# A change to a kernel

A Trainium2 kernel in Tile. Each change is traced through the code before it is run; then its result is given, and at the end why.

## The inputs

From the reference program:

~~~python
D_MODEL = 1024
BATCH = 1
SEQ = 512
DEPTH = 2
D_MIX = D_MODEL
N_MIXERS = 4
D_GROUP = D_MIX // N_MIXERS
HEAD_DIM = 64
N_HEADS = D_GROUP // HEAD_DIM
CONF_KERNEL = 31
SHORT_KERNEL = 3
POOL_WINDOWS = (2, 4, 8, 16)
POOL_GROUP = D_GROUP // len(POOL_WINDOWS)
CHUNK = 128
D_FF = 2816
N_IN_PIECES = 8
D_IN = N_IN_PIECES * D_GROUP
FFN_RESIDUAL = 0.5
EPS = 1e-6
kernel_name = "hybrid_macaron_parallel_conv_pool_gmlp"
_first_inputs = setup_inputs
_narrow_inputs = setup_inputs
~~~

The reference program's inputs, by name, type and shape:

~~~text
x: float32 [1, 512, 1024]
ffn1_norm: float32 [2, 1024]
ffn1_w1: float32 [2, 1024, 2816]
ffn1_w3: float32 [2, 1024, 2816]
ffn1_w2: float32 [2, 2816, 1024]
mix_norm: float32 [2, 1024]
w_in: float32 [2, 1024, 2048]
conf_conv_w: float32 [2, 31, 256]
conf_conv_b: float32 [2, 256]
conf_ln_g: float32 [2, 256]
conf_ln_b: float32 [2, 256]
sconv_w: float32 [2, 3, 256]
pool_w: float32 [2, 4, 64, 64]
pool_scale: float32 [2, 256]
gmlp_ln_g: float32 [2, 256]
gmlp_ln_b: float32 [2, 256]
gmlp_w_s: float32 [2, 4, 128, 128]
gmlp_b_s: float32 [2, 4, 128]
w_out: float32 [2, 1024, 1024]
ffn2_norm: float32 [2, 1024]
ffn2_w1: float32 [2, 1024, 2816]
ffn2_w3: float32 [2, 1024, 2816]
ffn2_w2: float32 [2, 2816, 1024]
final_norm: float32 [1024]
~~~

## The kernel

This version passes the check below.

~~~python
from contextlib import ExitStack
import numpy as np
import concourse.bass as bass
import concourse.tile as tile
from concourse import mybir
from concourse._compat import with_exitstack
from concourse.masks import make_identity
F32 = mybir.dt.float32
F32R = mybir.dt.float32r
AF = mybir.ActivationFunctionType
ALU = mybir.AluOpType
P = 128
T = 512
D = 1024
KD = D // P
DFF = 2816
KF = DFF // P
KH = KF // 2
DEPTH = 2
EPS = 1e-6
TAPS = 31
NB = T // P
WARM = 24
SUB = [(0, 2), (2, 2), (4, 2), (6, 2), (8, 2), (10, 1)]
MIX_ORDER = (4, 5, 2, 3, 6, 7)
C_CW = 0
C_CB = C_CW + 2 * TAPS
C_CG = C_CB + 2
C_CBB = C_CG + 2
C_SW = C_CBB + 2
C_PS = C_SW + 6
C_LAYER = C_PS + 2
C_IW = DEPTH * C_LAYER
C_R16 = C_IW + 2
C_ALL = C_R16 + 32
@with_exitstack
def trunk(ctx: ExitStack, tc: tile.TileContext, x, par, gains, tab, w13, w2, wi, wg, wo, out):
    nc = tc.nc
    V, S, G, PE = nc.vector, nc.scalar, nc.gpsimd, nc.tensor
    const = ctx.enter_context(tc.tile_pool(name="const", bufs=1))
    acts = ctx.enter_context(tc.tile_pool(name="acts", bufs=1))
    wts = ctx.enter_context(tc.tile_pool(name="wts", bufs=3))
    tmp = ctx.enter_context(tc.tile_pool(name="tmp", bufs=2))
    small = ctx.enter_context(tc.tile_pool(name="small", bufs=2))
    psm = ctx.enter_context(tc.tile_pool(name="psm", bufs=8, space=bass.MemoryType.PSUM))
    mean_w = const.tile([P, P], F32, name="mean_w")
    V.memset(mean_w, 1.0 / 256.0)
    ones = const.tile([P, 4], F32, name="ones")
    V.memset(ones, 1.0)
    expo = const.tile([P, 4], F32, name="expo")
    V.memset(expo, -0.5)
    warm = const.tile([P, 4], F32, name="warm")
    S.activation(warm, ones, AF.Silu)
    xt = [acts.tile([P, D], F32, name=f"x{b}", tag=f"x{b}") for b in range(NB)]
    def load_gain(i):
        g = tmp.tile([P, D], F32, tag="gain", name=f"gain{i}", bufs=1)
        nc.sync.dma_start(g, gains[i])
        return g
    for b in (2, 3):
        nc.sync.dma_start(xt[b], x[b])
    first_gain = load_gain(0)
    ident = const.tile([P, P], F32, name="ident")
    make_identity(nc, ident)
    def bank(name, shape=(P, T)):
        return psm.tile(list(shape), F32, tag="ps", name=name)
    def load(src, shape, name):
        raw = wts.tile(list(shape), F32, tag="raw", name=f"raw_{name}", bufs=6)
        nc.sync.dma_start(raw, src)
        return raw
    def split_w(raw, shape, name, pool=None, tags=("whi", "wlo")):
        pool = pool or wts
        hi = pool.tile(list(shape), F32R, tag=tags[0], name=f"whi_{name}")
        S.copy(hi, raw)
        lo = pool.tile(list(shape), F32R, tag=tags[1], name=f"wlo_{name}")
        V.tensor_tensor(lo, raw, hi.bitcast(F32), ALU.subtract)
        return hi, lo
    def load_w(src, ncol, name):
        return split_w(load(src, (P, ncol), name), (P, ncol), name)
    def mm3(ps, sh, sl, mh, ml, first, last, more=False):
        PE.matmul(ps, sh, mh, start=first, stop=False, skip_group_check=more)
        PE.matmul(ps, sh, ml, start=False, stop=False, skip_group_check=more)
        PE.matmul(ps, sl, mh, start=False, stop=last, skip_group_check=more)
    def rsqrt(v, n, name):
        y = small.tile([P, n], F32, tag=f"ry{n}", name=f"ry_{name}", bufs=4)
        G.tensor_tensor(y, v, expo[:, 0:n], ALU.pow)
        return y
    class Norm:
        def __init__(self, name, index):
            self.name, self.index = name, index
            self.quarters = index % 3 != 1
            self.ss, self.y, self.xn = {}, {}, {}
            self.gain = None
            self.op = {}
            self.t = {}
        def square(self, b, c):
            with tc.high_priority(offset=400):
                if b not in self.ss:
                    self.ss[b] = small.tile([P, 2], F32, tag="ss", name=f"ss_{self.name}{b}", bufs=4)
                sq = tmp.tile([P, T], F32, tag="sq", name=f"sq_{self.name}{b}{c}", bufs=1)
                S.activation(
                    sq, xt[b][:, c * T : (c + 1) * T], AF.Square, scale=1.0 / 32.0,
                    accum_out=self.ss[b][:, c : c + 1],
                )
        def root(self, b):
            with tc.high_priority(offset=400):
                if self.gain is None:
                    self.gain = first_gain if self.index == 0 else load_gain(self.index)
                v = small.tile([P, 1], F32, tag="nv", name=f"nv_{self.name}{b}", bufs=4)
                ss = self.ss[b]
                V.tensor_scalar(v, ss[:, 0:1], ss[:, 1:2], EPS, ALU.add, ALU.add)
                self.y[b] = rsqrt(v, 1, f"{self.name}{b}")
        def scale(self, b):
            if b not in self.y:
                self.root(b)
            with tc.high_priority(offset=400):
                xn = tmp.tile([P, D], F32, tag="xn", name=f"xn_{self.name}{b}")
                V.scalar_tensor_tensor(xn, xt[b], self.y[b], self.gain, ALU.mult, ALU.mult)
                self.xn[b] = xn
        def turned(self, b, q):
            ps = bank(f"pt_{self.name}{b}{q}", (P, 4, P))
            for k in range(4):
                c = (4 * q + k) * P
                PE.transpose(ps[:, k], self.xn[b][:, c : c + P], ident)
            return ps
        def operand(self, key, tag):
            t = acts.tile([P, 2, 4, 256], F32R, tag=tag, name=f"{key}_{self.name}")
            self.op[key] = t[:, 0], t[:, 1]
            return self.op[key]
        def sum_tile(self, key, j):
            self.t[key] = acts.tile([P, 4, 256], F32, tag=f"SU{j}", name=f"{key}f_{self.name}")
            return self.t[key]
        def turn(self, b):
            if not self.quarters:
                with tc.high_priority(offset=400):
                    if "h0" not in self.op:
                        for q in range(2):
                            for e, p in enumerate("hl"):
                                self.op[f"{p}{q}"] = acts.tile(
                                    [P, 4, T], F32R, tag=f"q{2 * q + e}", name=f"g{p}{q}_{self.name}"
                                )
                    s = slice(b * P, (b + 1) * P)
                    for q in range(2):
                        ps = self.turned(b, q)
                        hi, lo = self.op[f"h{q}"], self.op[f"l{q}"]
                        S.copy(hi[:, :, s], ps)
                        V.tensor_tensor(lo[:, :, s], ps, hi[:, :, s].bitcast(F32), ALU.subtract)
                return
            r = b // 2
            s = slice(b % 2 * P, (b % 2 + 1) * P)
            n = f"B{{}}{r + 1}"
            if n.format(1) not in self.op:
                if r == 1:
                    self.operand("B12", "q3")
                    self.operand("B22", "q2")
                    self.sum_tile("B12", 0)
                    self.sum_tile("B22", 1)
                else:
                    self.operand("B11", "q0")
                    self.operand("B21", "q4")
                    self.sum_tile("T4", 3)
            ps = []
            with tc.high_priority(offset=400):
                for q in range(2):
                    ps.append(self.turned(b, q))
                    hi, lo = self.op[n.format(q + 1)]
                    S.copy(hi[:, :, s], ps[q])
                    V.tensor_tensor(lo[:, :, s], ps[q], hi[:, :, s].bitcast(F32), ALU.subtract)
            t = self.t
            if r == 1:
                S.copy(t["B12"][:, :, s], ps[0])
                S.copy(t["B22"][:, :, s], ps[1])
            else:
                t1, t2, t4 = t["B12"][:, :, s], t["B22"][:, :, s], t["T4"][:, :, s]
                V.tensor_tensor(t1, ps[0], t1, ALU.subtract)
                V.scalar_tensor_tensor(t2, t1, -1.0, t2, ALU.mult, ALU.subtract)
                V.scalar_tensor_tensor(t4, t2, -1.0, ps[1], ALU.mult, ALU.subtract)
        def third(self):
            V.tensor_tensor(self.sum_tile("T3", 2), self.t["B22"], self.t["B12"], ALU.subtract)
            self.split("T3", "T3", "q6")
        def split(self, key, of, tag):
            hi, lo = self.operand(key, tag)
            S.copy(hi, self.t[of])
            V.tensor_tensor(lo, self.t[of], hi.bitcast(F32), ALU.subtract)
        def h(self, k):
            return self.op[f"h{k // 4}"][:, k % 4]
        def l(self, k):
            return self.op[f"l{k // 4}"][:, k % 4]
        def last(self, b):
            self.scale(b)
            nc.sync.dma_start(out[b], self.xn[b])
    HALF = (slice(0, 256), slice(256, 512))
    W = (P, 2, 4, P)
    def quarter_of(f, i, m, k, name):
        return load(w13[f, i, m, k], W, f"{name}{i}{m}{k}")
    def up(f, nrm, turns, name, raw=None):
        a = [
            [acts.tile([P, n, T], F32, tag=f"a{h}{j}", name=f"a{h}{j}_{name}") for j, (_, n) in enumerate(SUB)]
            for h in range(2)
        ]
        s1, s2 = {}, {}
        def sums(j):
            n = SUB[j][1]
            a11, a21 = a[0][j][:, :, HALF[0]], a[0][j][:, :, HALF[1]]
            a22 = a[1][j][:, :, HALF[1]]
            t = acts.tile([P, 2, n, 256], F32, tag=f"SU{j}", name=f"s_{name}{j}")
            s1[j], s2[j] = t[:, 0], t[:, 1]
            V.tensor_tensor(s1[j], a21, a22, ALU.subtract)
            V.tensor_tensor(s2[j], s1[j], a11, ALU.subtract)
            V.tensor_tensor(a21, a11, a21, ALU.subtract)
        i = KH - 1
        if raw is None:
            raw = {(m, k): quarter_of(f, i, m, k, name) for m in range(2) for k in range(2)}
        w = {}
        for n, (m, k) in enumerate(((0, 0), (0, 1), (1, 0), (1, 1))):
            hi = wts.tile(list(W), F32R, tag="whi" if n < 3 else "raw", name=f"whi_{name}{i}{m}{k}", bufs=3 if n < 3 else 6)
            S.copy(hi, raw[m, k])
            lo = wts.tile(list(W), F32R, tag="wlo" if n < 3 else "raw", name=f"wlo_{name}{i}{m}{k}", bufs=3 if n < 3 else 6)
            V.tensor_tensor(lo, raw[m, k], hi.bitcast(F32), ALU.subtract)
            w[m, k] = hi, lo
        ps = {(m, e): bank(f"p{2 * e + 1}_{name}{i}{m}") for m in range(2) for e in range(2)}
        nrm.third()
        for r in (1, 0):
            for m in range(2):
                for n, (x, y) in enumerate(((0, 0), (0, 1), (1, 0))):
                    if (r, m, n) == (1, 1, 1):
                        turns()
                    for e in range(2):
                        for k in range(KD):
                            PE.matmul(
                                ps[m, e][:, HALF[r]], w[m, k // 4][x][:, e, k % 4],
                                nrm.op[f"B{k // 4 + 1}{r + 1}"][y][:, k % 4],
                                start=n == 0 and k == 0, stop=n == 2 and k == KD - 1,
                            )
        for m in range(2):
            sg = tmp.tile([P, T], F32, tag="sg", name=f"sg_{name}{i}{m}", bufs=1)
            S.activation(sg, ps[m, 0], AF.Silu)
            V.tensor_tensor(a[m][-1][:, 0], ps[m, 1], sg, ALU.mult)
        sums(len(SUB) - 1)
        nrm.split("T2", "B22", "q1")
        nrm.split("T1", "B12", "q5")
        nrm.split("T4", "T4", "q3")
        def product(p, wv, key, first, last):
            hi, lo = wv
            g = nrm.op[key]
            for e in range(2):
                for k in range(4):
                    mm3(
                        p[:, e], hi[:, e, k], lo[:, e, k], g[0][:, k], g[1][:, k],
                        first and e == 0 and k == 0, last and k == 3, not first or e == 1,
                    )
        def gate(sg, p1, p3, to, sign):
            S.activation(sg, p1, AF.Silu, scale=sign)
            if sign > 0:
                V.tensor_tensor(to, p3, sg, ALU.mult)
            else:
                V.scalar_tensor_tensor(to, p3, sign, sg, ALU.mult, ALU.mult)
        for i in range(KH - 1):
            j, jj = i // 2, i % 2
            to = {(m, r): a[m][j][:, jj, HALF[r]] for m in range(2) for r in range(2)}
            nm = f"{name}{i}"
            def quarter(m, k, e):
                return load(w13[f, i, m, k], W, f"{nm}{e}")
            a11 = quarter(0, 0, "a")
            p1 = quarter(1, 0, "d")
            G.dma_start(p1, w13[f, i, 1, 1], accum_op=ALU.add)
            a12 = quarter(0, 1, "b")
            a21 = quarter(1, 0, "e")
            G.dma_start(a21, w13[f, i, 0, 0], accum_op=ALU.add)
            a22 = quarter(1, 1, "g")
            def sw(t, m):
                return split_w(t, W, f"{nm}{m}")
            X, Wb, Z = (bank(f"p{x}_{nm}", (P, 2, 256)) for x in "xwz")
            sn = tmp.tile([P, 2, 2, 256], F32, tag="xn", name=f"sn_{nm}")
            s5 = tmp.tile([P, 2, 256], F32, tag="sq", name=f"s5_{nm}", bufs=1)
            product(X, sw(a11, "a"), "B11", True, True)
            S.copy(sn[:, 0], X)
            product(Wb, sw(a12, "b"), "B21", True, True)
            V.tensor_tensor(a11, p1, a11, ALU.add)
            product(X, sw(a11, "c"), "T2", False, True)
            V.tensor_tensor(a12, a11, a12, ALU.add)
            S.copy(sn[:, 1], X)
            V.tensor_tensor(sn[:, 0], Wb, sn[:, 0], ALU.add)
            gate(sn[:, 0, 0], sn[:, 0, 0], sn[:, 0, 1], to[0, 0], 1.0)
            product(Z, sw(p1, "d"), "T1", True, True)
            S.copy(s5, Z)
            product(X, sw(a21, "e"), "T3", False, True)
            V.tensor_tensor(s5, X, s5, ALU.add)
            gate(s5[:, 0], s5[:, 0], s5[:, 1], to[1, 1], -1.0)
            product(Z, sw(a12, "f"), "B22", False, True)
            V.tensor_tensor(sn[:, 1], Z, sn[:, 1], ALU.add)
            gate(sn[:, 1, 0], sn[:, 1, 0], sn[:, 1, 1], to[0, 1], 1.0)
            product(X, sw(a22, "g"), "T4", False, True)
            sg = tmp.tile([P, 256], F32, tag="sg", name=f"sg_{nm}", bufs=1)
            gate(sg, X[:, 0], X[:, 1], to[1, 0], -1.0)
            if jj == 1:
                sums(j)
        return a, s1, s2
    def down(f, a, s1, s2, nxt, name, end=False):
        tt = [acts.tile([P, 4, T], F32, tag=f"q{q}", name=f"tt{q}_{name}") for q in range(3)]
        J = len(SUB)
        last = J - 1
        def tview(j):
            n = SUB[j][1]
            return tt[j // 2][:, (j % 2) * 2 : (j % 2) * 2 + n]
        def piece(r, c, j, m):
            k, n = SUB[j]
            return load(w2[f, r, c, :, k : k + n], (P, n, T), f"{name}{m}{j}")
        def add_on(j, r, c):
            k, n = SUB[j]
            G.dma_start(tview(j), w2[f, r, c, :, k : k + n], accum_op=ALU.add)
        def quarter(r, h, j):
            return a[h][j][:, :, HALF[r]]
        steps = []
        for one, two in ("ab", "de", "cf"):
            steps += [(one, 0), (one, 1)]
            for j in range(J - 2):
                steps += [(two, j), (one, j + 2)]
            steps += [(two, J - 2), (two, J - 1)]
        steps += [("g", j) for j in range(J)]
        raws, av, wv, asplits = {}, {}, {}, []
        def fetch(s):
            if s >= len(steps):
                return
            m, j = steps[s]
            where = {"a": (0, 0), "b": (0, 1), "c": (0, 1), "e": (1, 0), "g": (1, 1)}
            if m in where:
                raws[m, j] = piece(*where[m], j, m)
            if m == "c":
                raws["h", j] = piece(1, 1, j, "h")
        def presum(s):
            if s >= len(steps):
                return
            m, j = steps[s]
            if m == "b":
                V.tensor_tensor(tview(j), raws["a", j], raws["b", j], ALU.add)
            elif m == "c":
                V.tensor_tensor(raws["c", j], raws["c", j], raws["h", j], ALU.add)
            elif m == "f":
                V.tensor_tensor(s2[j], s2[j], quarter(0, 1, j), ALU.add)
        def prepare(s):
            if s >= len(steps):
                return
            m, j = steps[s]
            n = SUB[j][1]
            src = {
                "a": lambda: quarter(0, 0, j), "b": lambda: s1[j], "c": lambda: quarter(1, 0, j),
                "d": lambda: s2[j], "e": lambda: quarter(0, 1, j), "f": lambda: quarter(1, 1, j),
                "g": lambda: s2[j],
            }[m]()
            if s % 2 == 0:
                asplits.append(
                    acts.tile([P, 2, 2, 2 * 256], F32R, tag=f"q{4 + s // 2 % 3}", name=f"as_{name}{m}{j}")
                )
            t = asplits[-1]
            hi, lo = (t[:, s % 2, x, : n * 256].rearrange("p (n t) -> p n t", n=n) for x in range(2))
            raw = tview(j) if m in "bdf" else raws[m, j]
            if s % 4 == 3:
                w = acts.tile([P, 2, n, T], F32R, tag="q3", name=f"w_{name}{m}{j}")
                whi, wlo = w[:, 0], w[:, 1]
            else:
                whi = wts.tile([P, n, T], F32R, tag="whi", name=f"whi_{name}{m}{j}")
                wlo = wts.tile([P, n, T], F32R, tag="wlo", name=f"wlo_{name}{m}{j}")
            S.copy(whi, raw)
            S.copy(hi, src)
            V.tensor_tensor(wlo, raw, whi.bitcast(F32), ALU.subtract)
            V.tensor_tensor(lo, src, hi.bitcast(F32), ALU.subtract)
            av[s], wv[s] = (hi, lo), (whi, wlo)
            if m == "b":
                add_on(j, 1, 1)
            elif m == "d":
                add_on(j, 1, 0)
        banks = {}
        def product(s, tiles=(0, 1)):
            m, j = steps[s]
            x = {"a": "x", "d": "x", "c": "x", "b": "z", "g": "z", "e": "w", "f": "r"}[m]
            if x not in banks:
                banks[x] = [bank(f"p{x}{t}_{name}") for t in range(2)]
            n = SUB[j][1]
            more = m in "dcg"
            for t in tiles:
                ts = slice(t * P, (t + 1) * P)
                for i in range(n):
                    mm3(
                        banks[x][t], av[s][0][:, i, ts], av[s][1][:, i, ts], wv[s][0][:, i], wv[s][1][:, i],
                        not more and j == 0 and i == 0, j == last and i == n - 1, more,
                    )
        def add(r, c, t, x, sign):
            b = 2 * r + t
            xs = xt[b][:, c * T : (c + 1) * T]
            V.scalar_tensor_tensor(xs, banks[x][t], 0.5 * sign, xs, ALU.mult, ALU.add)
        def joins(s):
            m, j = steps[s]
            if (m, j) == ("a", last):
                for t in range(2):
                    add(0, 0, t, "x", 1)
            elif (m, j) == ("d", 0):
                for t in range(2):
                    add(1, 1, t, "z", 1)
            elif (m, j) == ("d", last):
                for t in range(2):
                    add(0, 1, t, "x", -1)
            elif (m, j) == ("c", 2):
                for t in range(2):
                    add(0, 0, t, "w", 1)
            elif (m, j) == ("c", 3):
                for t in range(2):
                    nxt.square(t, 0)
            elif (m, j) == ("c", last):
                for t in range(2):
                    add(1, 1, t, "x", -1)
                for t in range(2):
                    add(1, 0, t, "x", 1)
            elif (m, j) == ("f", last - 1):
                for t in range(2):
                    nxt.square(2 + t, 1)
            elif (m, j) == ("f", last):
                for t in range(2):
                    add(1, 0, t, "r", 1)
                for t in range(2):
                    nxt.square(2 + t, 0)
            elif (m, j) == ("g", 0):
                for t in range(2):
                    nxt.root(2 + t)
            elif (m, j) == ("g", 1):
                for t in range(2):
                    if end:
                        nxt.last(2 + t)
                    else:
                        nxt.scale(2 + t)
        with tc.manual_schedule(engines={mybir.EngineType.DVE, mybir.EngineType.Activation}):
            for s in range(7):
                fetch(s)
            for s in range(2, 5):
                presum(s)
            for s in range(3):
                prepare(s)
            tail = len(steps) - 2
            for s in range(tail):
                fetch(s + 7)
                presum(s + 5)
                prepare(s + 3)
                product(s)
                joins(s)
            if not end:
                for t in range(2):
                    nxt.turn(2 + t)
            for t in range(2):
                for s in (tail, tail + 1):
                    product(s, (t,))
                add(0, 1, t, "z", 1)
                nxt.square(t, 1)
                if t == 0:
                    nxt.root(t)
            for t in range(2):
                if end:
                    nxt.last(t)
                else:
                    nxt.scale(t)
    def ffn(f, nrm, nxt, name, turns, end=False, raw=None):
        down(f, *up(f, nrm, turns, name, raw), nxt, name, end)
    class Scratch:
        def __init__(self, nm):
            self.nm = nm
            self.free = {
                F32: [(f"SU{j}", 2) for j in range(5)] + [("SU5", 1), ("a05", 1), ("a15", 1)]
                + [(f"a{h}{j}", 2) for j in range(3) for h in range(2)],
                F32R: [("q4", 4), ("q5", 4), ("q6", 4), ("a03", 2), ("a13", 2)],
            }
            self.left = {F32: [], F32R: []}
        def __call__(self, name, dt=F32, shape=(P, T)):
            left = self.left[dt]
            if not left:
                tag, n = self.free[dt].pop(0)
                t = acts.tile([P, n, T], dt, tag=tag, name=f"scr_{name}")
                left.extend(t[:, i] for i in range(n))
            flat = left.pop(0)
            if len(shape) == 3:
                flat = flat.rearrange("p (a b) -> p a b", a=shape[1])
            return flat
    def mixers(l, nrm, nxt, turns):
        base = l * C_LAYER
        nm = f"L{l}"
        scratch = Scratch(nm)
        def col(c):
            return pt[:, c : c + 1]
        tg, tw, tp = (scratch(f"tab{i}_{nm}") for i in range(3))
        ws = scratch(f"ws_{nm}", shape=(P, 4, P))
        for i, t in enumerate((tg, tw, tp)):
            nc.sync.dma_start(t, tab[l, i])
        G.affine_select(
            ws, tw.rearrange("p (h t) -> p h t", t=P),
            pattern=[[0, 4], [1, P]], compare_op=ALU.is_ge, fill=0.0, base=0, channel_multiplier=-1,
        )
        def proj_w(mt):
            return load_w(wi[l, mt], D, f"{nm}i{mt}")
        def proj_mm(p, w, c=slice(0, T)):
            for k in range(KD):
                ks = slice(k * P, (k + 1) * P)
                mm3(p[:, c], w[0][:, ks], w[1][:, ks], nrm.h(k)[:, c], nrm.l(k)[:, c], k == 0, k == KD - 1)
        def proj(mt):
            w = proj_w(mt)
            p = bank(f"pi_{nm}{mt}")
            proj_mm(p, w)
            return p
        wgt = []
        for i, home in enumerate(((acts, ("a04", "a14")), (None, ("whi", "wlo")))):
            raw = load(wg[l, :, i * D : (i + 1) * D], (P, D), f"{nm}g{i}")
            wgt.append(split_w(raw, (P, D), f"{nm}g{i}", *home))
        vn = [None, None]
        def values(bp):
            pv = bank(f"pgv_{nm}{bp}", (P, 2, 256))
            for bb in range(2):
                b = 2 * bp + bb
                bs = slice(b * P, (b + 1) * P)
                for k in range(KD):
                    w = wgt[k // 4]
                    c = slice((k % 4) * 256, (k % 4 + 1) * 256)
                    mm3(pv[:, bb, :], nrm.h(k)[:, bs], nrm.l(k)[:, bs], w[0][:, c], w[1][:, c], k == 0, k == KD - 1)
            vt = scratch(f"gv_{nm}{bp}", shape=(P, 2, 256))
            st = small.tile([P, 2, 6], F32, tag="bst", name=f"bst_{nm}{bp}")
            mv = small.tile([P, 2, 2], F32, tag="bmv", name=f"bmv_{nm}{bp}")
            var = small.tile([P, 2], F32, tag="bva", name=f"bva_{nm}{bp}")
            for bb in range(2):
                V.bn_stats(st[:, bb], pv[:, bb])
                V.bn_aggr(mv[:, bb], st[:, bb])
            V.tensor_scalar_add(var, mv[:, :, 1], EPS)
            rs = rsqrt(var, 2, f"gl_{nm}{bp}")
            V.scalar_tensor_tensor(var, mv[:, :, 0], -1.0, rs, ALU.mult, ALU.mult)
            for bb in range(2):
                S.activation(
                    vt[:, bb], pv[:, bb], AF.Identity, bias=var[:, bb : bb + 1], scale=rs[:, bb : bb + 1]
                )
            V.tensor_tensor(vt, vt, tg[:, None, 0:256].broadcast_to([P, 2, 256]), ALU.mult)
            V.tensor_tensor(vt, vt, tg[:, None, 256:512].broadcast_to([P, 2, 256]), ALU.add)
            vn[bp] = vt
        ya = []
        def gated(j, pg, pv):
            g = scratch(f"cg_{nm}{j}")
            S.activation(g, pg, AF.Sigmoid)
            v = scratch(f"cv_{nm}{j}")
            V.tensor_tensor(v, pv, g, ALU.mult)
            ya.append((v, g))
        values(1)
        wgate, wval = proj_w(2), proj_w(0)
        pg, pv = bank(f"pi_{nm}2"), bank(f"pi_{nm}0")
        proj_mm(pg, wgate, HALF[1])
        turns()
        proj_mm(pv, wval, HALF[1])
        proj_mm(pg, wgate, HALF[0])
        proj_mm(pv, wval, HALF[0])
        gated(0, pg, pv)
        pg = proj(3)
        gated(1, pg, proj(1))
        values(0)
        mix = {}
        def pool(j):
            pp = proj(10 + j)
            xp = scratch(f"px_{nm}{j}")
            S.copy(xp, pp)
            bufs = [scratch(f"pw_{nm}{j}{i}") for i in range(2)]
            cur = xp
            for i, w in enumerate((1, 2) if j == 0 else (1, 2, 4, 8)):
                nx = bufs[i % 2]
                if i < (1 if j == 0 else 3):
                    S.copy(nx[:, 0:w], cur[:, 0:w])
                    V.tensor_tensor(nx[:, w:], cur[:, w:], cur[:, : T - w], ALU.add)
                else:
                    S.copy(nx[0:64], cur[0:64])
                    S.copy(nx[64:P, 0:w], cur[64:P, 0:w])
                    V.tensor_tensor(nx[64:P, w:], cur[64:P, w:], cur[64:P, : T - w], ALU.add)
                cur = nx
            d = bufs[0]
            n = slice(0, 16)
            V.tensor_tensor(d[:, n], cur[:, n], pt[:, C_R16 + 16 * j : C_R16 + 16 * j + 16], ALU.mult)
            V.tensor_tensor(d[:, n], d[:, n], xp[:, n], ALU.subtract)
            V.scalar_tensor_tensor(d[:, 16:], cur[:, 16:], col(C_IW + j), xp[:, 16:], ALU.mult, ALU.subtract)
            return d
        def pooled(j, d):
            py = bank(f"py_{nm}{j}")
            PE.matmul(py, tp[:, 256 + j * P : 256 + (j + 1) * P], d, start=True, stop=True)
            hi = scratch(f"yc_{nm}{j}h", F32R)
            S.activation(hi, py, AF.Copy, scale=col(base + C_PS + j))
            lo = scratch(f"yc_{nm}{j}l", F32R)
            V.scalar_tensor_tensor(lo, py, col(base + C_PS + j), hi.bitcast(F32), ALU.mult, ALU.subtract)
            mix[4 + j] = hi, lo
        def split2(t, name):
            hi = scratch(f"{name}h", F32R)
            S.copy(hi, t)
            lo = scratch(f"{name}l", F32R)
            V.tensor_tensor(lo, t, hi.bitcast(F32), ALU.subtract)
            return hi, lo
        def sconv(j, between):
            pc = proj(6 + j)
            c = scratch(f"sc_{nm}{j}")
            S.copy(c, pc)
            px = proj(8 + j)
            between()
            V.tensor_tensor(c, px, c, ALU.mult)
            acc = scratch(f"sa_{nm}{j}")
            for kk in range(3):
                cw = col(base + C_SW + j * 3 + 2 - kk)
                if kk == 0:
                    S.activation(acc, c, AF.Copy, scale=cw)
                else:
                    V.scalar_tensor_tensor(
                        acc[:, kk:], c[:, : T - kk], cw, acc[:, kk:], ALU.mult, ALU.add
                    )
            pb = proj(4 + j)
            V.tensor_tensor(acc, pb, acc, ALU.mult)
            mix[2 + j] = split2(acc, f"yb_{nm}{j}")
        def gating(j):
            pu = proj(12 + j)
            u = scratch(f"gu_{nm}{j}")
            S.copy(u, pu)
            pm = bank(f"pm_{nm}{j}")
            for b in range(NB):
                for hh in range(2):
                    h = 2 * j + hh
                    PE.matmul(
                        pm[hh * 64 : (hh + 1) * 64, b * P : (b + 1) * P],
                        vn[b // 2][:, b % 2, h * 64 : (h + 1) * 64],
                        ws[:, h, :],
                        start=True, stop=True,
                    )
            y = scratch(f"yd_{nm}{j}")
            V.tensor_tensor(
                y.rearrange("p (n t) -> p n t", t=P), pm.rearrange("p (n t) -> p n t", t=P),
                tp[:, None, j * P : (j + 1) * P].broadcast_to([P, NB, P]), ALU.add,
            )
            V.tensor_tensor(y, y, u, ALU.mult)
            mix[6 + j] = split2(y, f"yd_{nm}{j}")
        ds = [pool(j) for j in range(2)]
        for j in range(2):
            sconv(j, lambda: pooled(j, ds[j]))
        for j in range(2):
            gating(j)
        wr, pw = {}, {}
        def fetch(c):
            for i in range(3):
                src = wo[l, c, :, 2 * i : 2 * i + 2]
                raw = load(src, (P, 2, T), f"{nm}o{c}{i}")
                wr[c, i] = split_w(raw, (P, 2, T), f"{nm}o{c}{i}")
        def part(b, c):
            pw[b, c] = bank(f"po_{nm}{b}{c}")
            bs = slice(b * P, (b + 1) * P)
            for i in range(3):
                for e in range(2):
                    hi, lo = mix[MIX_ORDER[2 * i + e]]
                    mm3(
                        pw[b, c], hi[:, bs], lo[:, bs], wr[c, i][0][:, e], wr[c, i][1][:, e],
                        i == 0 and e == 0, False,
                    )
        fetch(0)
        for kk in range(TAPS):
            for j in range(2):
                v, acc = ya[j]
                cw = col(base + C_CW + j * TAPS + TAPS - 1 - kk)
                if kk == 0:
                    S.activation(acc, v, AF.Identity, bias=col(base + C_CB + j), scale=cw)
                else:
                    V.scalar_tensor_tensor(acc[:, kk:], v[:, : T - kk], cw, acc[:, kk:], ALU.mult, ALU.add)
        part(2, 0)
        part(3, 0)
        pmn = bank(f"pmn_{nm}")
        for j in range(2):
            PE.matmul(pmn, mean_w, ya[j][1], start=(j == 0), stop=(j == 1))
        part(0, 0)
        part(1, 0)
        for j in range(2):
            V.tensor_tensor(ya[j][1], ya[j][1], pmn, ALU.subtract)
            S.activation(ya[j][0], ya[j][1], AF.Square)
        pst = bank(f"pst_{nm}")
        for b in range(NB):
            for j in range(2):
                PE.matmul(
                    pst[:, b : b + 1], ya[j][0][:, b * P : (b + 1) * P], ones[:, 0:1],
                    start=(j == 0), stop=(j == 1),
                )
        fetch(1)
        part(2, 1)
        v4 = small.tile([P, NB], F32, tag="rv4", name=f"rv_{nm}")
        V.tensor_scalar(v4, pst[:, 0:NB], 1.0 / 256.0, EPS, ALU.mult, ALU.add)
        rc = rsqrt(v4, NB, f"cl_{nm}")
        pr = bank(f"pr_{nm}")
        for b in range(NB):
            PE.transpose(pr[:, b * P : (b + 1) * P], rc[:, b : b + 1].broadcast_to([P, P]), ident)
        part(3, 1)
        for j in range(2):
            y, sg = ya[j][1], ya[j][0]
            g, b = col(base + C_CG + j), col(base + C_CBB + j)
            V.tensor_tensor(y, y, pr, ALU.mult)
            S.activation(sg, y, AF.Sigmoid, bias=b, scale=g)
            V.tensor_scalar(y, y, g, b, ALU.mult, ALU.add)
            V.tensor_tensor(y, y, sg, ALU.mult)
            mix[j] = split2(y, f"ya_{nm}{j}")
        wah, wal = (acts.tile([P, 2, 2, T], F32R, tag=f"q{e}", name=f"oa{'hl'[e]}_{nm}") for e in range(2))
        for c in range(2):
            raw = load(wo[l, c, :, 6:8], (P, 2, T), f"{nm}oa{c}")
            S.copy(wah[:, c], raw)
            V.tensor_tensor(wal[:, c], raw, wah[:, c].bitcast(F32), ALU.subtract)
        def ending(b, c):
            bs = slice(b * P, (b + 1) * P)
            for e in range(2):
                hi, lo = mix[e]
                mm3(pw[b, c], hi[:, bs], lo[:, bs], wah[:, c, e], wal[:, c, e], False, e == 1)
            with tc.high_priority(offset=400):
                xs = xt[b][:, c * T : (c + 1) * T]
                V.tensor_tensor(xs, pw[b, c], xs, ALU.add)
            nxt.square(b, c)
        part(0, 1)
        for b in (2, 3):
            ending(b, 0)
            ending(b, 1)
            nxt.scale(b)
        part(1, 1)
        for b in (0, 1):
            ending(b, 0)
            nxt.turn(2 + b)
            ending(b, 1)
            nxt.scale(b)
    ctx.enter_context(tc.manual_schedule(engines={mybir.EngineType.PE, mybir.EngineType.Pool}))
    pd = bank("pd")
    def warm_up(n):
        for _ in range(n):
            PE.matmul(pd[:, 0:P], mean_w, mean_w, start=True, stop=True)
    nrm = Norm("n0", 0)
    raw = {}
    with tc.manual_schedule(
        engines={mybir.EngineType.DVE, mybir.EngineType.Activation, mybir.EngineType.SP}
    ):
        for k in range(2):
            raw[0, k] = quarter_of(0, KH - 1, 0, k, "f0a")
        for b in (0, 1):
            nc.sync.dma_start(xt[b], x[b])
        for k in range(2):
            raw[1, k] = quarter_of(0, KH - 1, 1, k, "f0a")
        pt = const.tile([P, C_ALL], F32, name="pt")
        nc.sync.dma_start(pt, par)
        warm_up(WARM)
        for b in (2, 3):
            for c in range(2):
                nrm.square(b, c)
            nrm.scale(b)
        for b in (2, 3):
            nrm.turn(b)
            warm_up(3)
    for b in (0, 1):
        for c in range(2):
            nrm.square(b, c)
        nrm.scale(b)
    for l in range(DEPTH):
        def turns(nrm=nrm):
            for b in (0, 1):
                nrm.turn(b)
        nx = Norm(f"m{l}", 3 * l + 1)
        ffn(2 * l, nrm, nx, f"f{l}a", turns, raw=raw)
        raw = None
        nrm = nx
        def turns(nrm=nrm):
            for b in (0, 1):
                nrm.turn(b)
        nx = Norm(f"b{l}", 3 * l + 2)
        mixers(l, nrm, nx, turns)
        nrm = nx
        def turns(nrm=nrm):
            for b in (0, 1):
                nrm.turn(b)
        nx = Norm(f"a{l + 1}", 3 * l + 3)
        ffn(2 * l + 1, nrm, nx, f"f{l}b", turns, end=l + 1 == DEPTH)
        nrm = nx
def _lay_out(a):
    f = {k: np.asarray(v) for k, v in a.items()}
    L = DEPTH
    def cols(v):
        return v.reshape(-1, P).T
    par = np.zeros((P, C_ALL), np.float32)
    tab = np.zeros((L, 3, P, T), np.float32)
    for l in range(L):
        b = l * C_LAYER
        par[:, b + C_CW : b + C_CW + 2 * TAPS] = (
            f["conf_conv_w"][l].reshape(TAPS, 2, P).transpose(2, 1, 0).reshape(P, -1)
        )
        par[:, b + C_CB : b + C_CB + 2] = cols(f["conf_conv_b"][l])
        par[:, b + C_CG : b + C_CG + 2] = cols(f["conf_ln_g"][l])
        par[:, b + C_CBB : b + C_CBB + 2] = cols(f["conf_ln_b"][l])
        par[:, b + C_SW : b + C_SW + 6] = (
            f["sconv_w"][l].reshape(3, 2, P).transpose(2, 1, 0).reshape(P, -1)
        )
        par[:, b + C_PS : b + C_PS + 2] = cols(f["pool_scale"][l])
        tab[l, 0, :, 0:256] = f["gmlp_ln_g"][l][None]
        tab[l, 0, :, 256:512] = f["gmlp_ln_b"][l][None]
        tab[l, 2, :, 0:256] = (
            np.repeat(f["gmlp_b_s"][l], 64, axis=0).reshape(2, P, P).transpose(1, 0, 2).reshape(P, -1)
        )
        tab[l, 1] = f["gmlp_w_s"][l].transpose(2, 0, 1).reshape(P, -1)
        pw = tab[l, 2, :, 256:512].reshape(P, 2, P)
        for g in range(4):
            r = slice((g % 2) * 64, (g % 2) * 64 + 64)
            pw[r, g // 2, r] = f["pool_w"][l, g]
    for j, (wa, wb) in enumerate(((2, 4), (8, 16))):
        for r, w in ((slice(0, 64), wa), (slice(64, P), wb)):
            par[r, C_IW + j] = 1.0 / w
            par[r, C_R16 + 16 * j : C_R16 + 16 * j + 16] = 1.0 / np.minimum(np.arange(1, 17), w)
    def up(w):
        return w.reshape(2, 4, P, 2, KH, P).transpose(4, 3, 0, 2, 1, 5)
    def tiles(w, m):
        k = w.shape[0] // P
        return w.reshape(k, P, m, P).transpose(2, 1, 0, 3).reshape(m, P, k * P)
    norms, w13, w2 = [], [], []
    for l in range(L):
        norms += [f["ffn1_norm"][l], f["mix_norm"][l], f["ffn2_norm"][l]]
        for n in ("ffn1", "ffn2"):
            w13.append(np.stack([up(f[f"{n}_w1"][l]), up(f[f"{n}_w3"][l])], axis=4))
            w2.append(f[f"{n}_w2"][l].reshape(2, KH, P, 2, T).transpose(0, 3, 2, 1, 4))
    norms.append(f["final_norm"])
    gains = np.stack([np.broadcast_to(v, (P, D)) for v in norms])
    wi = np.stack([tiles(f["w_in"][l][:, : 14 * P], 14) for l in range(L)])
    wg = np.stack(
        [f["w_in"][l][:, 14 * P :].reshape(KD, P, 256).transpose(1, 0, 2).reshape(P, -1) for l in range(L)]
    )
    wt = np.stack([f["w_out"][l].reshape(KD, P, 2, T).transpose(2, 1, 0, 3) for l in range(L)])
    wo = wt[:, :, :, list(MIX_ORDER) + [0, 1]]
    c = np.ascontiguousarray
    return {
        "x": c(f["x"].reshape(NB, P, D)), "par": par, "gains": c(gains), "tab": tab,
        "w13": c(np.stack(w13)), "w2": c(np.stack(w2)), "wi": c(wi), "wg": c(wg), "wo": c(wo),
    }
def kernel(**inputs):
    import concourse.bacc as bacc
    from concourse.bass_utils import run_bass_kernel_spmd
    arrays = _lay_out(inputs)
    nc = bacc.Bacc("TRN2", target_bir_lowering=False, num_devices=1)
    args = [
        nc.dram_tensor(n, a.shape, mybir.dt.from_np(a.dtype), kind="ExternalInput").ap()
        for n, a in arrays.items()
    ]
    args.append(nc.dram_tensor("out", (NB, P, D), F32, kind="ExternalOutput").ap())
    with tile.TileContext(nc) as tc:
        trunk(tc, *args)
    r = run_bass_kernel_spmd(nc, [arrays], core_ids=[0])
    return np.ascontiguousarray(r.results[0]["out"].reshape(1, T, D))
~~~

## The check

Each version is built for the chip and then run in the instruction-level simulator with its race detector on. The run must end, and the outputs must be finite and agree with the reference within bounds. A version can fail by a data race, a semaphore race, a deadlock, NaN or inf, wrong values, a read of memory that it has not written, or a refusal by the build. The simulator fills memory that was never written with NaN and refuses most reads of bytes that still belong to an earlier tile. Tile gives a tile its slot at its first write; tiles of one tag take their slots in the order in which the code first writes them, while other ready work may be reordered; a deadlock over slots is found when the kernel is built. The race detector takes semaphore waits and drains, with what follows from them, as order. Queue order serves between TensorE's matmuls and transposes, except in the row-tile case below; on another engine it does not order a compute instruction's write after an earlier compute instruction's read, whatever the distance. It also counts as data races, when nothing orders them, two engines on one PSUM bank and 32-partition quadrant, reads included; two matmuls from different row tiles of one tiling mode into one bank and quadrant; and two Pool instructions in which different Q7 cores both read or both write the same 16 partitions, the cores being counted from each operand's start partition. A wait on an engine's compute instruction covers its earlier compute instructions. Most reads of SBUF or PSUM bytes last written under another tensor's name are refused, padding included.

## Change 1, to the kernel above

~~~diff
--- before.py
+++ after.py
@@ -89,11 +89,13 @@
             self.name, self.index = name, index
             self.quarters = index % 3 != 1
             self.ss, self.y, self.xn = {}, {}, {}
+            self.order = {}
             self.gain = None
             self.op = {}
             self.t = {}
         def square(self, b, c):
             with tc.high_priority(offset=400):
+                self.order.setdefault(b, []).append(c)
                 if b not in self.ss:
                     self.ss[b] = small.tile([P, 2], F32, tag="ss", name=f"ss_{self.name}{b}", bufs=4)
                 sq = tmp.tile([P, T], F32, tag="sq", name=f"sq_{self.name}{b}{c}", bufs=1)
@@ -106,9 +108,10 @@
                 if self.gain is None:
                     self.gain = first_gain if self.index == 0 else load_gain(self.index)
                 v = small.tile([P, 1], F32, tag="nv", name=f"nv_{self.name}{b}", bufs=4)
-                ss = self.ss[b]
-                V.tensor_scalar(v, ss[:, 0:1], ss[:, 1:2], EPS, ALU.add, ALU.add)
-                self.y[b] = rsqrt(v, 1, f"{self.name}{b}")
+                c0, c1 = self.order[b]
+                G.tensor_scalar(v, self.ss[b][:, c0 : c0 + 1], EPS, None, ALU.add)
+                self.y[b] = small.tile([P, 1], F32, tag="ny", name=f"ny_{self.name}{b}", bufs=4)
+                G.tensor_scalar(self.y[b], self.ss[b][:, c1 : c1 + 1], v, -0.5, ALU.add, ALU.pow)
         def scale(self, b):
             if b not in self.y:
                 self.root(b)
@@ -418,10 +421,8 @@
                     add(1, 0, t, "r", 1)
                 for t in range(2):
                     nxt.square(2 + t, 0)
+                    nxt.root(2 + t)
             elif (m, j) == ("g", 0):
-                for t in range(2):
-                    nxt.root(2 + t)
-            elif (m, j) == ("g", 1):
                 for t in range(2):
                     if end:
                         nxt.last(2 + t)
@@ -449,8 +450,7 @@
                     product(s, (t,))
                 add(0, 1, t, "z", 1)
                 nxt.square(t, 1)
-                if t == 0:
-                    nxt.root(t)
+                nxt.root(t)
             for t in range(2):
                 if end:
                     nxt.last(t)
@@ -640,10 +640,11 @@
                 src = wo[l, c, :, 2 * i : 2 * i + 2]
                 raw = load(src, (P, 2, T), f"{nm}o{c}{i}")
                 wr[c, i] = split_w(raw, (P, 2, T), f"{nm}o{c}{i}")
-        def part(b, c):
-            pw[b, c] = bank(f"po_{nm}{b}{c}")
+        def part(b, c, pieces=(0, 1, 2)):
+            if (b, c) not in pw:
+                pw[b, c] = bank(f"po_{nm}{b}{c}")
             bs = slice(b * P, (b + 1) * P)
-            for i in range(3):
+            for i in pieces:
                 for e in range(2):
                     hi, lo = mix[MIX_ORDER[2 * i + e]]
                     mm3(
@@ -659,8 +660,10 @@
                     S.activation(acc, v, AF.Identity, bias=col(base + C_CB + j), scale=cw)
                 else:
                     V.scalar_tensor_tensor(acc[:, kk:], v[:, : T - kk], cw, acc[:, kk:], ALU.mult, ALU.add)
-        part(2, 0)
-        part(3, 0)
+        part(2, 0, (0, 1))
+        part(3, 0, (0, 1))
+        part(2, 0, (2,))
+        part(3, 0, (2,))
         pmn = bank(f"pmn_{nm}")
         for j in range(2):
             PE.matmul(pmn, mean_w, ya[j][1], start=(j == 0), stop=(j == 1))
~~~

### Trace

1. The diff, in order.
   - `Norm.__init__`: new dict `self.order`. `square`: appends `c` to `self.order[b]`.
   - `root`: the `V.tensor_scalar` and the `rsqrt` call become two `G.tensor_scalar` calls. The intermediate stays in tag `nv`; the result goes to a new tag `ny`, [128,1] F32, bufs 4. It reads columns `c0` and `c1` of `ss`.
   - `joins`: `root(2+t)` moves from ("g",0) to ("f",last), after each `square(2+t,0)`; `scale`/`last` moves from ("g",1) to ("g",0).
   - End of `down`: `root(t)` runs for both t.
   - `part`: new `pieces` argument, and the bank is made only if `(b, c)` is missing from `pw`. The calls for (2,0) and (3,0) split into pieces (0,1), then (2,).

2. Does `c0, c1 = self.order[b]` always unpack two distinct entries? At the start, `for c in range(2): nrm.square(b, c)` precedes `scale(b)`, so the list is [0,1]. In `mixers`, `ending(b,0)` and `ending(b,1)` precede `scale(b)`: [0,1]. In `down`, b=2 gets `square(2,1)` at ("f",4), then `square(2,0)` at ("f",5): [1,0]. For b=0, `square(0,0)` comes at ("c",3) and `square(0,1)` in the final loop: [0,1]. Every `root` comes after both calls, and each Norm has its own dict. Both columns of `ss` are thus written, under that name, before they are read.

3. Are the values the same? The first call gives v = ss[c0] + EPS. The second gives (ss[c1] + v)^(-0.5): op0 add uses scalar1 = v, op1 pow uses -0.5. The old result was (ss0 + ss1 + EPS)^(-0.5). Only the rounding order differs, and float32 rounding of a mean square is far below any sensible bound.

4. Are the operands legal on Pool? `ss`, `v` and `ny` all come from `small`, which is SBUF, so the ban on GpSimd touching PSUM is not met. Pool already executes `ALU.pow` through `G.tensor_tensor`. A two-op tensor_scalar with a [128,1] F32 pointer and an immediate has the operand form that the old Vector line used. The call with `None` as second scalar has only one operator, so op1 is unused. The Trainium skill does not say which ALU operators Pool's tensor_scalar accepts; nothing printed gives a refusal, so a small risk stays.

5. Is Pool-to-Pool order kept for v? The Trainium skill (GPSIMD Engine Reference) warns that consecutive Pool instructions are no barrier between Q7 cores when one core reads partitions another wrote. Both instructions use [128,1] operands starting at partition 0, so core k writes and reads 16k..16k+15 only. Tile also sees the write and read of the tile `v` and places the needed wait. The two-cores-on-the-same-partitions rule is not met.

6. Slots: can `ny` or `nv` wedge? Each Norm makes four `ny` tiles, in the order 2,3,0,1. Their only reader is `scale(b)`. The next Norm's first `ny` needs the slot of this Norm's b=2, whose scale ran long before. `nv` is read only by the second Pool line right after it. The tag `ry1` has no caller left, since remaining `rsqrt` calls use n=2 and n=4; `ny` replaces its four [128,1] slots, so space does not grow.

7. Can Pool's manual order now block? Pool, like PE, runs in program order. In `down` the accumulate DMAs are issued in `prepare` for "b" and "d"; all those steps precede the "cf" block. At ("f",5), Pool waits for `square(2,1)` and `square(2,0)`. The latter follows `add(1,0,t,"r",1)` on DVE, which follows the PE product of ("f",5), already emitted. None of these needs a later Pool instruction. After that come `root(3)`, then `root(0)` and `root(1)`, then the next phase's Pool work. No cycle appears.

8. Does the early `scale(2+t)` at ("g",0) read finished residuals? For b=2,3, column half 1 gets z at ("d",0) and x at ("c",5). Half 0 gets x at ("c",5) and r at ("f",5). The "cf" sequence ends c4,f3,c5,f4,f5, so all four adds precede ("g",0), and `square(2+t,1)` at f4 follows c5. DVE is in program order there, and `scale` waits on Pool's `ny`, which depends on nothing later on DVE.

9. Are the `xn` and `gain` slots available one step sooner? `xn` has two slots; the `sn` tiles of `up` are consumed by `sums` and gates before the `down` products. `scale(2)` and `scale(3)` take both. `scale(0)` and `scale(1)` come after the two `turn(2+t)` transposes, or after the output DMAs when `end` holds. `gain` has one slot, whose earlier tile was last read by the previous norm's `scale(1)`, already done. `load_gain` still occurs once per Norm, inside the first `root`, before any `scale`.

10. End loop: t=0 does product, add, `square(0,1)`, `root(0)`; t=1 the same. `root(1)` was formerly made inside `scale(1)`; now `scale(1)` finds `b` in `self.y`. Its inputs come from Activation work just before it, so no deadlock arises.

11. Is the split `part` still one accumulation? `part(2,0,(0,1))` makes the bank and issues four mm3 groups; start is set only at i=0, e=0. `part(3,0,(0,1))` does that in its own bank. The later (2,) calls find the key in `pw` and pass `first` False, so they add. A `first_mm` clears only its own bank, per the PSUM page, and these are two different banks. Each gets twelve of mm3's three-matmul operand pairs in total only after `ending`, as before in substance.
   Correction: the count per bank is six pairs (three pieces times two) before `ending`, then two more from `ending`, the last with stop True.

12. Are the operands ready at the new order? Pieces 0,1 use MIX_ORDER entries 4,5,2,3; piece 2 uses 6,7. `gating` filled 6 and 7 before `fetch(0)`. The three `whi`/`wlo` pairs remain held until `part(1,0)`, and `fetch(1)` follows it. The tiles' first-write order in tag `ps` is still (2,0), (3,0), `pmn`.

13. Weighing: no ordering, slot or data fault is found. The riskiest new access is the Pool read of `v` straight after its Pool write, closed by the equal partition ranges and Tile's own dependency on `v`. What remains is the possible build refusal of the Pool tensor_scalar form, unsupported by any printed line. The forecast is that the version passes.

Verdict before the run: it passes the check (chance of passing: 85 in 100).

### Result

The version was refused by the build.

~~~text
AssertionError: tensor_scalar on nc.gpsimd: op0=add and op1=pow must each be one of bypass, add, subtract, mult, max, min, is_equal, is_gt, is_ge, is_le, is_lt, the Pool engine's TENSOR_SCALAR op set (neuron-cc: NCC_IXCG966 "Instruction engine check failed (Pool)"; a bit-vector op pair is a Vector-engine-only form there, NCC_IBIR766). not_equal and the bit-vector ops run on nc.vector.tensor_scalar; divide, pow, mod and abs_max on neither engine's tensor_scalar
  line 842, in kernel: trunk(tc, *args)
  line 746, in trunk: nrm.scale(b)
  line 117, in scale: self.root(b)
  line 114, in root: G.tensor_scalar(self.y[b], self.ss[b][:, c1 : c1 + 1], v, -0.5, ALU.add, ALU.pow)
~~~

## Trying a fix

The message refuses `tensor_scalar` on Pool with op0=add and op1=pow: Pool's list for that form has add but no pow. Its line 114 is the second new `G.tensor_scalar` of `root`, reached at the first `nrm.scale(b)`, message line 746. Step 4 inferred the form from Pool's `G.tensor_tensor` pow and from the old Vector line, whose operators were both add; neither shows pow inside a tensor_scalar. The first new call, a lone add with EPS, stands before line 114 and was passed. A repair can add column `c1` and then raise the sum on Pool. pow in `V.tensor_scalar` is refused too, so the helper `rsqrt`, which raises by `expo` through `G.tensor_tensor`, serves. No other printed tensor_scalar uses pow.

~~~diff
--- before.py
+++ after.py
@@ -111,6 +111,6 @@
                 c0, c1 = self.order[b]
                 G.tensor_scalar(v, self.ss[b][:, c0 : c0 + 1], EPS, None, ALU.add)
-                self.y[b] = small.tile([P, 1], F32, tag="ny", name=f"ny_{self.name}{b}", bufs=4)
-                G.tensor_scalar(self.y[b], self.ss[b][:, c1 : c1 + 1], v, -0.5, ALU.add, ALU.pow)
+                G.tensor_tensor(v, self.ss[b][:, c1 : c1 + 1], v, ALU.add)
+                self.y[b] = rsqrt(v, 1, f"{self.name}{b}")
         def scale(self, b):
             if b not in self.y:
~~~

Only add in tensor_scalar and add and pow in tensor_tensor remain on Pool. The three instructions use SBUF columns from partition 0, so each Q7 core keeps to its own partitions, and Tile orders the accesses to `v`. Tag `ry1` replaces `ny` with four slots of equal size. The sum is EPS plus both columns as intended. The remaining risk is a second fault in the earlier `scale` calls or the split `part`, which the build had not reached. Chance of passing: 88 in 100.

The patched version passed the check.

The pass confirms that the build takes the three Pool instructions of `root` and that the rest of change 1 holds with them; the patched version was not run on a chip. The patch cures the fault, giving up the fused add and power. Writing the power into `ny` with `expo[:, 0:1]` would have kept that tag. "Only add in tensor_scalar and add and pow in tensor_tensor remain on Pool" holds for `root`: `G.affine_select` uses `ALU.is_ge`.

## Why change 1 failed

An ALU operator is allowed per engine and per instruction, and the build compares both operators of a Pool `tensor_scalar` with that instruction's own set. The rule comes from the message. Before the change the sum used `V.tensor_scalar` with two adds, and the power went through `rsqrt`, a `tensor_tensor` with the exponent in a tile, so neither operator stood outside its instruction's set.

On a chip. The build refuses this version, so no program exists and nothing reaches a chip.

The trace in hindsight. Step 4 went wrong. It carried `pow` over from one instruction to another: "Pool already executes `ALU.pow` through `G.tensor_tensor`". It then took the operand form of the old `V.tensor_scalar` as a second precedent, and closed on "nothing printed gives a refusal". It called that gap a small risk, and step 13 kept the forecast of a pass beside it.

The printed code gave a hint but no proof: the only `pow` is in `rsqrt`, fed by a tile `expo` filled with -0.5, though an immediate would have been simpler. The operator list itself first appears in the message, so the forecast needed knowledge of the builder's rules.

Step 6 says that `ry1` has no caller left, which was right for this version; the patched version brings the caller back. Step 11 first miscounted the operand pairs, then corrected itself to six before `ending` and two in it, which matches `part` and `ending`. Step 9 has two slips that did not matter here: `sums` reads the `a` tiles and not `sn`, which the gates consume, and the gain of Norm 0 is loaded up front as `first_gain`, not inside its first `root`.

To carry over. When a change moves an ALU operator from one instruction to another, as here `pow` from Pool's `tensor_tensor` to its `tensor_scalar`, check the operator against that instruction's own set on that engine; its use in another instruction shows nothing.
